# A change to a kernel

A Trainium2 kernel in raw Bass for eight cores. Each change is traced through the code before it is run; then its result is given, and at the end why.

## The inputs

From the reference program:

~~~python
D_MODEL = 2048
BATCH = 4
SEQ = 2048
DEPTH = 1
N_META = 16
S5_WIDTH = 1024
S5_GROUP = 16
S5_GROUPS = S5_WIDTH // S5_GROUP
S5_STATE = 64
N_DIR = 2
CONV_WIDTH = 1024
CONV_K = 3
FFN_HIDDEN = ((math.ceil(8 * D_MODEL / 3) + 255) // 256) * 256
IN_COLS = S5_WIDTH + 3 * CONV_WIDTH + 2 * D_MODEL
RMS_EPS = 1e-6
DT_MIN = 1e-3
DT_MAX = 1e-1
LAM_RE_MAX = -1e-4
kernel_name = 'hybrid_s5_shortconv_gated_encoder_block'
def setup_inputs(seed: int = 0) -> dict:
    key = jax.random.key(seed)
    ks = jax.random.split(key, 32)
    f32 = jnp.float32
    G, P, Q = S5_GROUPS, S5_STATE, S5_GROUP
    def nrm(k, shape, scale):
        return jax.random.normal(k, shape, f32) * scale
    x = nrm(ks[0], (BATCH, SEQ, D_MODEL), 1.0)
    meta = nrm(ks[1], (N_META, D_MODEL), 1.0)
    g_mix_pre = 1.0 + nrm(ks[2], (DEPTH, D_MODEL), 0.02)
    g_mix_post = 1.0 + nrm(ks[3], (DEPTH, D_MODEL), 0.02)
    g_ffn_pre = 1.0 + nrm(ks[4], (DEPTH, D_MODEL), 0.02)
    g_ffn_post = 1.0 + nrm(ks[5], (DEPTH, D_MODEL), 0.02)
    w_in = nrm(ks[6], (DEPTH, D_MODEL, IN_COLS), D_MODEL ** -0.5)
    gate_b = nrm(ks[7], (DEPTH, 2 * D_MODEL), 0.01)
    n_idx = jnp.arange(P, dtype=f32)
    lam_re = -0.5 + nrm(ks[8], (DEPTH, N_DIR, G, P), 0.01)
    lam_im = math.pi * n_idx + nrm(ks[9], (DEPTH, N_DIR, G, P), 0.01)
    log_dt = jax.random.uniform(ks[10], (DEPTH, N_DIR, G), f32,
                                math.log(DT_MIN), math.log(DT_MAX))
    b_re = nrm(ks[11], (DEPTH, N_DIR, G, P, Q), (2.0 * Q) ** -0.5)
    b_im = nrm(ks[12], (DEPTH, N_DIR, G, P, Q), (2.0 * Q) ** -0.5)
    c_re = nrm(ks[13], (DEPTH, N_DIR, G, Q, P), (2.0 * P) ** -0.5)
    c_im = nrm(ks[14], (DEPTH, N_DIR, G, Q, P), (2.0 * P) ** -0.5)
    d_skip = nrm(ks[15], (DEPTH, S5_WIDTH), 1.0)
    w_glu = nrm(ks[16], (DEPTH, S5_WIDTH, S5_WIDTH), S5_WIDTH ** -0.5)
    b_glu = nrm(ks[17], (DEPTH, S5_WIDTH), 0.01)
    w_s_up = nrm(ks[18], (DEPTH, S5_WIDTH, D_MODEL), S5_WIDTH ** -0.5)
    conv_w = nrm(ks[19], (DEPTH, CONV_K, CONV_WIDTH), CONV_K ** -0.5)
    conv_b = nrm(ks[20], (DEPTH, CONV_WIDTH), 0.01)
    w_c_up = nrm(ks[21], (DEPTH, CONV_WIDTH, D_MODEL), CONV_WIDTH ** -0.5)
    w_o = nrm(ks[22], (DEPTH, D_MODEL, D_MODEL), D_MODEL ** -0.5)
    w_ffn_in = nrm(ks[23], (DEPTH, D_MODEL, 2 * FFN_HIDDEN), D_MODEL ** -0.5)
    w_ffn_out = nrm(ks[24], (DEPTH, FFN_HIDDEN, D_MODEL), FFN_HIDDEN ** -0.5)
    return {'x': x, 'meta': meta, 'g_mix_pre': g_mix_pre, 'g_mix_post': g_mix_post,
            'g_ffn_pre': g_ffn_pre, 'g_ffn_post': g_ffn_post, 'w_in': w_in, 'gate_b': gate_b,
            'lam_re': lam_re, 'lam_im': lam_im, 'log_dt': log_dt, 'b_re': b_re, 'b_im': b_im,
            'c_re': c_re, 'c_im': c_im, 'd_skip': d_skip, 'w_glu': w_glu, 'b_glu': b_glu,
            'w_s_up': w_s_up, 'conv_w': conv_w, 'conv_b': conv_b, 'w_c_up': w_c_up,
            'w_o': w_o, 'w_ffn_in': w_ffn_in, 'w_ffn_out': w_ffn_out}
~~~

## The kernel

This version passes the check below. Parts that the changes do not touch are left out, as marked.

~~~python
import math
from contextlib import ExitStack
import numpy as np
import ml_dtypes
import concourse.bass as bass
import concourse.mybir as mybir
from concourse.ap import AP
from concourse.bass_utils import run_bass_kernel_spmd
F32 = mybir.dt.float32
BF16 = mybir.dt.bfloat16
I32 = mybir.dt.int32
ALU = mybir.AluOpType
AF = mybir.ActivationFunctionType
D = 2048
NTOK = 1024
NROW = 2080
NCH = 260
FFN = 5632
NFC = FFN // 128
TWO_PI = 2.0 * math.pi
SIN_S = 1.0 - 1e-5
NCORES = 8
# ... lines 23 to 28 stand in the diff
class Op:
    def __init__(self, idx, eng, fns, cost, deps, prio, dma, slot, table, lag):
        self.idx, self.eng, self.fns, self.cost, self.deps = idx, eng, fns, cost, deps
        self.prio, self.dma, self.slot, self.table, self.lag = prio, dma, slot, table, lag
        self.is_output = False
class Sched:
    ENG = ("pe", "act", "dve", "pool", "sp")
# ... lines 36 to 38 left out
    def __init__(self, nc, stack):
        self.nc, self.stack = nc, stack
        self.eng = {"pe": nc.tensor, "act": nc.scalar, "dve": nc.vector, "pool": nc.gpsimd, "sp": nc.sync}
        self.ops = []
        self.last_w, self.readers, self.seen = {}, {}, set()
        self.inherit, self.touch, self.tiles = {}, {}, []
        self.stream = "A"
        self.sub = None
    def tile(self, name, shape, dtype, addr):
        nbytes = int(np.prod(shape[1:])) * (2 if dtype == BF16 else 4)
        lo, hi = addr, addr + nbytes
        assert LO + hi <= HI, ("SBUF overflow", name, hi)
        assert name not in self.touch, name
        inh = set()
        for (n, a, b) in self.tiles:
            if a < hi and lo < b:
                inh |= self.touch[n]
                inh |= self.inherit[n]
        self.inherit[name] = inh
        self.touch[name] = set()
        self.tiles.append((name, lo, hi))
        return self.nc.alloc_sbuf_tensor_at(name, list(shape), dtype, offset=LO + addr)
    def add(self, eng, fns, cost, reads, writes, dma=None, slot=None, table=None, lag=0.0):
        idx = len(self.ops)
        deps = set()
        for k in list(reads) + list(writes):
            tn = k[0] if isinstance(k, tuple) else k
            if k not in self.seen:
                self.seen.add(k)
                deps |= self.inherit.get(tn, set())
            if tn in self.touch:
                self.touch[tn].add(idx)
        for k in reads:
            if k in self.last_w:
                deps.add(self.last_w[k])
            if isinstance(k, tuple) and k[0] == "ps":
                for r in self.readers.get(k, ()):
# ... lines 76 to 84 stand in the diff
            self.last_w[k] = idx
            self.readers[k] = []
        base = self.BASE_D[eng] if self.stream == "D" else self.BASE[self.stream]
        prio = (base + self.sub if self.sub is not None else base, idx)
        self.ops.append(Op(idx, eng, fns, cost, deps, prio, dma, slot, table, lag))
        return self.ops[-1]
    def order(self):
        n = len(self.ops)
        users = [[] for _ in range(n)]
        left = [0] * n
        for o in self.ops:
            left[o.idx] = len(o.deps)
            for d in o.deps:
                users[d].append(o.idx)
# ... lines 99 to 106 left out
        table = None
        out = []
        self.start_at = at
        while len(out) < n:
# ... lines 111 to 121 left out
            cost = o.cost
# ... lines 123 to 142 left out
    def emit(self):
# ... lines 144 to 149 left out
        def wait(e, src, val):
# ... lines 151 to 157 left out
            self.eng[e].wait_ge(sem[src] if src in cnt else dsem[src], val)
        for i in seq:
            o = self.ops[i]
            need = {}
            for d in o.deps:
                src, val = where[d]
                if need.get(src, 0) < val:
                    need[src] = val
            for src, val in sorted(need.items()):
                wait(o.eng, src, val)
            if o.dma is not None:
                if o.slot not in dsem:
                    dsem[o.slot] = self.stack.enter_context(self.nc.semaphore("d_" + o.slot))
                    dcnt[o.slot] = 0
                dcnt[o.slot] += 16
                o.fns[0](self.eng[o.eng]).then_inc(dsem[o.slot], 16)
                where[i] = (o.slot, dcnt[o.slot])
            else:
                for f in o.fns:
                    ins = f(self.eng[o.eng])
                cnt[o.eng] += 1
                ins.then_inc(sem[o.eng], 1)
                where[i] = (o.eng, cnt[o.eng])
        for o in self.ops:
# ... lines 182 to 189 stand in the diff
            return lambda e: e.matmul(o, lhsT=l, rhs=r, start=st, stop=sp)
        fns = [one(*it[:5]) for it in items]
        self.add("pe", fns, sum(max(0.06, it[5] / 2400.0 + 0.0025) for it in items), reads, writes, lag=lag)
    def transposes(self, items, reads, writes):
        def one(o, i, idn):
            return lambda e: e.transpose(out=o, in_=i, identity=idn)
        self.add("pe", [one(*it) for it in items], 0.08 * len(items), reads, writes)
    def act(self, out, in_, func, n, reads, writes, bias=0.0, scale=1.0, accum=None):
        ap = (not isinstance(bias, float)) + (not isinstance(scale, float))
        cost = 0.19 + 0.09 * ap + n / 1200.0 + (0.19 if accum is not None else 0.0)
        kw = {} if accum is None else {"accum_out": accum}
        if func == AF.Copy and isinstance(scale, float) and scale == 1.0:
            fn = lambda e: e.copy(out=out, in_=in_)
        elif isinstance(bias, float) and bias == 0.0:
            fn = lambda e: e.activation(out=out, in_=in_, func=func, scale=scale, **kw)
        else:
            fn = lambda e: e.activation(out=out, in_=in_, func=func, bias=bias, scale=scale, **kw)
        self.add("act", [fn], cost, reads, writes, table=TABLE_SET.get(func))
    def tt(self, out, a, b, op, n, reads, writes, f=1.0):
        self.add("dve", [lambda e: e.tensor_tensor(out=out, in0=a, in1=b, op=op)], (n * f + 151) / 960.0, reads, writes)
    def stt(self, out, in0, scalar, in1, op0, op1, n, reads, writes):
        self.add("dve", [lambda e: e.scalar_tensor_tensor(out=out, in0=in0, scalar=scalar, in1=in1, op0=op0, op1=op1)],
                 (n + 151) / 960.0, reads, writes)
    def ts(self, out, in0, s1, s2, op0, op1, n, reads, writes, f=0.5):
# ... lines 214 to 221 left out
    def copy(self, out, in_, n, reads, writes, f=1.0):
# ... lines 223 to 232 left out
        S = Sched(nc, stack)
# ... lines 234 to 237 left out
def _program(nc, S):
    def din(name, shape, dt=F32):
        return nc.dram_tensor(name, list(shape), dt, kind="ExternalInput").ap()
    def scratch(name, shape, dt):
        return nc.dram_tensor(name, list(shape), dt, kind="Internal").ap()
    xseq = din("xseq", [NROW, D])
    lam_d = din("lam", [128, 192])
    pB_d = din("pB", [8, 128, 512])
    vecs_d = din("vecs", [128, 136])
    cf_d = din("cf", [128, 1412])
    cb_d = din("cb", [128, 448], BF16)
    gains_d = din("gains", [4, 128, D])
    w_in = din("w_in", [64, 128, 16 * 128])
    w_glu = din("w_glu", [128, 8 * 1024])
    w_s_up = din("w_s_up", [16, 128, 8 * 128])
    w_c_up = din("w_c_up", [16, 128, 8 * 128])
    w_o = din("w_o", [4, 128, 16 * 512])
# ... lines 255 to 263 stand in the diff
    rr = {"s": 0, "d": 0, "all": 0}
    def bank(p):
        i = pools[p][rr[p] % len(pools[p])]
        rr[p] += 1
        return ps[i], ("ps", i)
    def flat(ap):
        n = len(ap.ap) - 1
        names = "abcdef"[:n]
        return ap.rearrange("p " + " ".join(names) + " -> p (" + " ".join(names) + ")")
    cb = S.tile("cb", [128, 448], BF16, 0)
    kpos = S.tile("kpos", [128, 260], F32, 896)
    vecs = S.tile("vecs", [128, 136], F32, 1952)
    hb = S.tile("hb", [128, 40], F32, 2496)
# ... lines 277 to 280 left out
    V_GB, V_BGLU, V_CW, V_CB, V_DSK = 0, 32, 40, 64, 72
    hT = S.tile("hT", [128, 16, 1026], BF16, 3072)
    XIN = [S.tile("xin%d" % i, [128, D], F32, 35904 + 8192 * i) for i in range(3)]
    gpre = S.tile("gpre", [128, D], F32, 60480)
    XS = [S.tile("xs%d" % i, [128, D], BF16, 68672 + 4096 * i) for i in range(2)]
    wus = S.tile("wus", [128, 8, 16, 128], BF16, 76864)
    hTf = S.tile("hTf", [128, 16, 512], BF16, 109632)
# ... lines 288 to 294 stand in the diff
        slot = "xin%d" % (i % 3)
        if kind == "edge":
            S.dma("sp", xb[0:16, :], xseq[0:16, :], 131072, slot, writes=[key + (0,)])
            S.dma("sp", xb[16:32, :], xseq[NROW - 16:NROW, :], 131072, slot, writes=[key + (1,)])
# ... lines 299 to 310 stand in the diff
        kind, t = tiles[i]
        P = 32 if kind == "edge" else 128
        xb, xk = XIN[i % 3], [("xin%d" % (i % 3), 0), ("xin%d" % (i % 3), 1)]
        xs, sk = XS[i % 2], ("xs%d" % (i % 2),)
        sc, ck = small[0:P, i:i + 1], ("small", i)
        S.act(xs[0:P, :], xb[0:P, :], AF.Square, D, xk, [sk, ck], accum=sc)
        S.act(sc, sc, AF.Sqrt, 1, [ck], [ck], bias=1e-6, scale=1.0 / D)
        S.recip(sc, sc, [ck], [ck])
        S.stt(xs[0:P, :], xb[0:P, :], sc, gpre[0:P, :], ALU.mult, ALU.mult, D, xk + [ck, "gpre"], [sk])
    def trans(i):
        kind, t = tiles[i]
        xs, sk = XS[i % 2], ("xs%d" % (i % 2),)
        if kind == "edge":
            pb, pk = bank("d")
# ... lines 325 to 330 left out
        for h in range(2):
            pb, pk = bank("d")
# ... lines 333 to 335 left out
            src = pv.rearrange("p (a b) -> p a b", a=8)
            if kind == "own":
                dst, dk = hT[:, 8 * h:8 * h + 8, 128 * t:128 * t + 128], ("hT", t)
            else:
                dst, dk = hTf[:, 8 * h:8 * h + 8, 128 * (t % 4):128 * (t % 4) + 128], ("hTf", t % 4)
            if h == 0:
                S.act(dst, src, AF.Copy, 1024, [pk], [dk + (h,)])
            else:
# ... lines 344 to 361 stand in the diff
        S.copy(dst, src, 128, ["uedge"], [("ubuf", m, 2) for m in range(8)])
    norm(0)
    for i in range(len(tiles)):
        if i + 1 < len(tiles):
            norm(i + 1)
# ... lines 367 to 398 stand in the diff
    (s_lr, s_dt, s_ldt, s_th, s_zr, s_zi, s_den, s_t1, s_t2, s_t3, s_rho, s_phi) = range(12)
    def sv(i):
        return sm[:, i, :]
    def sk(i):
        return ("sm", i)
    NT = 18 * 64
    def range_reduce(r, x, q, n, keys):
        rk, xk, qk = keys
# ... lines 407 to 420 left out
    S.act(SS, T1, AF.Sin, NT, [K_[4]], [K_[2]], scale=SIN_S)
# ... lines 422 to 451 left out
    S.tt(m8(WI), t1v, t2v, ALU.add, 512, [K_[4], K_[5]], [("wtab", 1)])
    S.act(sv(s_rho), EE[:, 1024:1088], AF.Copy, 64, [K_[1]], [sk(s_rho)])
    S.ts(sv(s_t1), sv(s_th), 8.0, 2 * TWO_PI, ALU.mult, ALU.add, 64, [sk(s_th)], [sk(s_t1)])
    range_reduce(sv(s_phi), sv(s_t1), qi[:, 0:64], 64, (sk(s_phi), sk(s_t1), "qi"))
# ... lines 456 to 467 stand in the diff
        cc = lambda i: mk(pB[:, i, :], [[16, 8], [0, 8], [1, 16]])
        aa = lambda v: mk(v, [[1, 8], [64, 8], [0, 16]], off=8 * b)
        v4 = lambda v: v.rearrange("p (a b c) -> p a b c", a=8, b=8)
        ta, tb = PT[:, 0, :], PT[:, 1, :]
        ka, kb = ("ptmp", 0), ("ptmp", 1)
        w0, w1 = ("wtab", 0), ("wtab", 1)
        m1 = lambda i: flat(M1[p][:, i, :, :])
# ... lines 475 to 488 left out
    def prep2(b):
# ... lines 490 to 492 left out
        for d in range(2):
            bs = [bank("s") for _ in range(2)]
            items = []
# ... lines 496 to 503 left out
            for hh in range(2):
                mkey = ("Mst%d" % p, d, hh)
                dst = Mst[p][:, d, hh, :, :]
# ... lines 507 to 509 left out
            items = []
            for gq in range(4):
                n = 4 * d + gq
                for ri in range(2):
                    for hh in range(2):
                        r0, r1 = 64 * hh, 64 * hh + 64
                        items.append((bs[hh][0][:, 128 * gq + 64 * ri:128 * gq + 64 * ri + 64], Wt[r0:r1, ri, n, :],
                                      I2b[r0:r1, :], True, True, 64))
# ... lines 518 to 541 stand in the diff
        n0 = b * 8 + d * 4
        for gq in range(4):
            S.act(tA[:, gq * NP:(gq + 1) * NP], kpos[:, 0:NP], AF.Copy, NP, ["kpos", sk(s_phi)], [("trA", gq)], scale=sm[:, s_phi, n0 + gq:n0 + gq + 1])
        TK = [("trA", gq) for gq in range(4)]
        S.ts(tB[:, 0:W], tA[:, 0:W], 1.0 / TWO_PI, None, ALU.mult, None, W, TK, ["trB"])
        S.stt(tA[:, 0:W], tB[:, 0:W], -TWO_PI, tA[:, 0:W], ALU.mult, ALU.add, W, TK + ["trB"], TK)
        S.act(SN[d][:, W:2 * W], tA[:, 0:W], AF.Sin, W, TK, [("SN%d" % d, 1)], scale=SIN_S)
# ... lines 549 to 555 left out
    def scan_stage(b, d):
        p = b % 2
        NP = NPOS[d]
        W = 4 * NP
        n0 = b * 8 + d * 4
        for gq in range(4):
            bs = [bank("s") for _ in range(2)]
            items = []
# ... lines 564 to 569 left out
            for ri in range(2):
                S.act(Xt[:, ri * W + gq * NP:ri * W + (gq + 1) * NP], bs[ri][0][:, 0:NP], AF.Copy, NP, [bs[ri][1], sk(s_rho)], [("Xt", ri, gq)],
                      scale=sm[:, s_rho, n0 + gq:n0 + gq + 1])
# ... lines 573 to 584 left out
        cs = mk(CO[d][:], [[0, 2], [NP, 4], [1, 128]], off=k0)
# ... lines 586 to 591 left out
    def out_stage(b):
        p = b % 2
        for g8 in range(8):
# ... lines 595 to 597 left out
        items = []
# ... lines 599 to 616 left out
        go, gk = GO[b % 2], "go%d" % (b % 2)
        S.act(flat(go[:]), flat(yt[:]), AF.Gelu_apprx_tanh, 1024, [("yt", 0), ("yt", 1)], [gk])
        S.dma("sp", g_d[b], flat(go[:]), 262144, gk, reads=[gk], writes=[("g_d", b)])
    S.sub = 0
    prep1(0)
    prep2(0)
    S.sub = 9
# ... lines 624 to 626 left out
    for b in range(8):
        S.sub = 10 * (b + 1)
# ... lines 629 to 635 left out
        if b + 2 < 8:
            S.sub = 10 * (b + 1) + 15
            prep1(b + 2)
            prep2(b + 2)
# ... lines 640 to 648 stand in the diff
        ring[0] += 1
        S.dma("pool", flat(WR_[i][:, 0:k, :]), src, k * 65536, "wr%d" % i, writes=[("wr%d" % i,)])
        return WR_[i], ("wr%d" % i,)
    HT = [("hT", t, h) for t in range(8) for h in range(2)]
    HALO = [("hT", 8), ("hT", 9)]
# ... lines 654 to 661 stand in the diff
            for (lo, hi) in S3:
                pb, pk = bank("d")
                S.mms([(pb[:, 0:hi - lo], wb[:, k, :], hT[:, k, lo:hi], k == 0, k == 15, hi - lo) for k in range(16)],
                      [wk] + HT + HALO, [pk])
                for (a, z, c) in xmap(lo, hi):
                    src, dst, n = pb[:, a - lo:z - lo], xcs[:, c:c + z - a], z - a
                    key = ("xcs", lo, a)
                    if s == 0:
                        S.act(dst, src, AF.Copy, n, [pk], [key])
# ... lines 671 to 682 stand in the diff
            S.mms([(pb[:, 0:512], wb[:, k, :], hT[:, k, cs], k == 0, k == 15, 512) for k in range(16)], [wk] + HT, [pk])
            S.tt(cv[:, j, cs], pb[:], vv[:, cs], ALU.mult, 512, [pk, "vv"], [("cv", j, blk)])
    CV = [[("cv", j, blk) for j in range(8)] for blk in range(2)]
    TC = [S.tile("tc%d" % i, [128, 512], F32, 48192 + 2048 * i) for i in range(2)]
    YS = [S.tile("ys%d" % i, [128, 512], F32, 52352 + 2048 * i) for i in range(2)]
    for m in range(16):
        wc, wck = wload(w_c_up[m], 8)
        wg, wgk = wload(w_in[48 + m])
        for blk in range(2):
            cs = slice(512 * blk, 512 * blk + 512)
            pc, pck = bank("d")
            S.mms([(pc[:], wc[:, k, :], cv[:, k, cs], k == 0, k == 7, 512) for k in range(8)], [wck] + CV[blk], [pck])
            pg, pgk = bank("d")
# ... lines 696 to 717 stand in the diff
            pb, pk = bank("all")
            S.mms([(pb[:], wgl[:, k, 128 * m:128 * m + 128], gT2[:, k, 512 * blk:512 * blk + 512], k == 0, k == 7, 512) for k in range(8)],
# ... lines 720 to 745 stand in the diff
        for kq in range(4):
            S.dma("pool", flat(wo[:, nb, 4 * kq:4 * kq + 4, :]), w_o[nb][:, 2048 * kq:2048 * kq + 2048], 1048576, "wo%d" % nb,
                  reads=[("mgd", max(0, 4 * nb + kq - 2), 0)], writes=[("wo", nb, kq)])
    gpost = S.tile("gpost", [128, D], F32, 162880)
    gfpre = S.tile("gfpre", [128, D], F32, 171072)
    S.dma("sp", gpost[:], gains_d[1], 1048576, "gpost", writes=["gpost"])
# ... lines 752 to 754 left out
    XG = [S.tile("xg%d" % i, [128, D], BF16, 203840 + 4096 * i) for i in range(2)]
# ... lines 756 to 759 left out
        S.act(dst, src, AF.Sqrt, 1, srck, [dk], bias=bias, scale=1.0 / D)
        S.recip(dst, dst, [dk], [dk])
    for t in range(8):
        os_, ok = OS[t % 2], "os%d" % (t % 2)
        xg, xk = XG[t % 2], ("xg%d" % (t % 2),)
        S.dma("sp", xr[:], xseq[16 + 128 * t:144 + 128 * t, :], 1048576, "xr", writes=["xr"])
        for nb in range(4):
            pb, pk = bank("all")
# ... lines 768 to 776 left out
        S.stt(os_[:], os_[:], r1, xr[:], ALU.mult, ALU.add, D, OK + [r1k, "xr"], OK)
        S.dma("sp", hs_d[128 * t:128 * t + 128, :], os_[:], 1048576, ok, reads=OK, writes=[("hs_d", t)])
        S.act(xg[:], os_[:], AF.Square, D, OK, [xk, r2k], accum=r2)
        rnorm(r2, r2k, r2, [r2k], 1e-6)
        S.stt(xg[:], os_[:], r2, gfpre[:], ALU.mult, ALU.mult, D, OK + [r2k, "gfpre"], [xk])
        for h in range(2):
            pb, pk = bank("all")
            pv = pb[:].bitcast(BF16)
            S.transposes([(pv[:, k * 128:(k + 1) * 128], xg[:, (8 * h + k) * 128:(8 * h + k + 1) * 128], identb) for k in range(8)],
                         [xk, "cb"], [pk])
            src = pv.rearrange("p (a b) -> p a b", a=8)
            dst = hN[:, 8 * h:8 * h + 8, 128 * t:128 * t + 128]
            if h == 0:
                S.act(dst, src, AF.Copy, 1024, [pk], [("hN", t, h)])
            else:
                S.copy(dst, src, 1024, [pk], [("hN", t, h)], f=0.5)
    WF = [S.tile("wf%d" % i, [128, 16, 128], BF16, 35904 + 4096 * i) for i in range(5)]
    SG = [S.tile("sgt%d" % i, [128, 512], F32, 56384 + 2048 * i) for i in range(4)]
    agr = S.tile("agr", [128, NFC, NTOK], BF16, 64576)
# ... lines 796 to 802 left out
    for mi in range(NFC):
        wg, wgk = fload(w_fi[mi])
        wu, wuk = fload(w_fi[NFC + mi])
        for blk in range(2):
            cs = slice(512 * blk, 512 * blk + 512)
            pg, pgk = bank("all")
            S.mms([(pg[:], wg[:, k, :], hN[:, k, cs], k == 0, k == 15, 512) for k in range(16)], [wgk] + HN[blk], [pgk])
            pu, puk = bank("all")
            S.mms([(pu[:], wu[:, k, :], hN[:, k, cs], k == 0, k == 15, 512) for k in range(16)], [wuk] + HN[blk], [puk])
            ti = (2 * mi + blk) % 4
# ... lines 813 to 832 stand in the diff
    for nb in range(4):
        for kc in range(4):
            S.dma("pool", flat(WFO[kc][:]), w_fo[4 * kc + nb], 11 * 262144, "wfo%d" % kc,
                  reads=[("agr", 14 + 6 * kc, 0)] if nb == 0 else [], writes=[("wfo%d" % kc,)])
            if nb == 3:
                continue
            if kc == 0:
                bs = [(ps[t], ("ps", t)) for t in range(8)]
            for t in range(8):
# ... lines 842 to 849 stand in the diff
        evac(t, 3, pb, pk)
# ... lines 851 to 862 stand in the diff
    cb = np.zeros((128, 448), np.float32)
    cb[:, 0:128] = np.eye(128)
    cb[:, 128:192] = np.concatenate([np.eye(64), np.eye(64)], 0)
    cb[:, 192:320] = (jj >= ii)
    cb[:, 320:448] = (ii >= jj)
    expo = np.zeros((18, 8, 2, 4), np.float32)
# ... lines 869 to 871 left out
    expo[16], expo[17] = 8, 1
    cf = np.concatenate([expo.reshape(-1), np.arange(NCH, dtype=np.float32)])
    return np.ascontiguousarray(np.broadcast_to(cf[None, :], (128, 1412))), cb.astype(ml_dtypes.bfloat16)
def _blocks(w, n):
    k, c = w.shape[0] // 128, w.shape[1] // n
    return np.ascontiguousarray(np.asarray(w).reshape(k, 128, c, n).transpose(2, 1, 0, 3)).reshape(c, 128, k * n)
def _core_inputs(inp, b, half, shared):
# ... lines 879 to 889 stand in the diff
    src = [np.asarray(inp[k])[0] for k in ("lam_re", "lam_im", "log_dt", "b_re", "b_im", "c_re", "c_im")]
    for d in range(2):
        o = od[d]
# ... lines 893 to 904 left out
    vecs = np.zeros((128, 136), np.float32)
# ... lines 906 to 913 left out
    vecs[:, 72:136] = np.tile(np.asarray(inp["d_skip"][0]).reshape(64, 16).T, (8, 1))
# ... lines 915 to 918 left out
def kernel(**inputs):
    inp = {k: np.asarray(v) for k, v in inputs.items()}
    cf, cb = _consts()
    gains = np.stack([np.broadcast_to(inp[k][0][None, :], (128, D)) for k in ("g_mix_pre", "g_mix_post", "g_ffn_pre", "g_ffn_post")]).astype(np.float32)
    shared = {
# ... lines 924 to 927 left out
        "w_ffn_out": np.concatenate([_blocks(inp["w_ffn_out"][0][1408 * i:1408 * i + 1408], 512) for i in range(4)], 0),
    }
    in_maps = [_core_inputs(inp, c // 2, c % 2, shared) for c in range(NCORES)]
    if "nc" not in _NC_CACHE:
        _NC_CACHE["nc"] = build_nc()
    nc = _NC_CACHE["nc"]
# ... lines 934 to 940 stand in the diff
            out[c // 2, 1024:] = o[::-1]
    return out
~~~

## The check

Each version is built for the chip and then run in the instruction-level simulator with its race detector on. The run must end, and the outputs must be finite and agree with the reference within bounds. A version can fail by a data race, a semaphore race, a deadlock, NaN or inf, wrong values, a read of memory that it has not written, or a refusal by the build. The simulator fills memory that was never written with NaN and refuses most reads of bytes that still belong to an earlier tile.

## Change 1, to the kernel above

~~~diff
--- before.py
+++ after.py
@@ -23,6 +23,7 @@
 LO = 16512
 HI = 229376
 NPOS = (130, 258)
+EARLY = (1, 3, 5, 7, 9, 11)
 TABLE_SET = {AF.Sqrt: "sqrt", AF.Exp: "exp", AF.Gelu_apprx_tanh: "gelu", AF.Sin: "silu", AF.Tanh: "silu", AF.Silu: "silu"}
 def mk(v, dims, off=0):
     return AP(v.tensor, v.offset + off, [list(v.ap[0])] + [list(d) for d in dims])
@@ -76,9 +77,10 @@
                     if self.ops[r].eng != eng:
                         deps.add(r)
         for k in writes:
-            if k in self.last_w:
+            rd = self.readers.get(k, ())
+            deps.update(rd)
+            if k in self.last_w and not rd:
                 deps.add(self.last_w[k])
-            deps.update(self.readers.get(k, ()))
         for k in reads:
             self.readers.setdefault(k, []).append(idx)
         for k in writes:
@@ -182,8 +184,8 @@
             if o.is_output:
                 wait("sp", o.slot, 16)
         self.n_sems = len(dsem) + len(cnt)
-    def dma(self, q, out, in_, nbytes, slot, reads=(), writes=(), is_output=False):
-        o = self.add(q, [lambda e: e.dma_start(out=out, in_=in_)], 1.0 if q == "pool" else 0.1, reads, writes, dma=nbytes, slot=slot)
+    def dma(self, q, out, in_, nbytes, slot, reads=(), writes=(), is_output=False, lag=0.0):
+        o = self.add(q, [lambda e: e.dma_start(out=out, in_=in_)], 1.0 if q == "pool" else 0.4, reads, writes, dma=nbytes, slot=slot, lag=lag)
         o.is_output = is_output
     def mms(self, items, reads, writes, lag=0.0):
         def one(o, l, r, st, sp):
@@ -255,9 +257,10 @@
     w_fi = din("w_ffn_in", [88, 128, 16 * 128])
     w_fo = din("w_ffn_out", [16, 128, 11 * 512])
     out_d = nc.dram_tensor("out", [NTOK, D], F32, kind="ExternalOutput").ap()
-    u_d = scratch("u_d", [8, 128, 8 * NCH], BF16)
+    u_d = scratch("u_d", [2, 8, 128, 8 * 130], BF16)
     g_d = scratch("g_d", [8, 128, 8 * 128], BF16)
     yc_d = scratch("yc_d", [16, 128, NTOK], F32)
+    gs_d = scratch("gs_d", [16, 128, NTOK], F32)
     hs_d = scratch("hs_d", [NTOK, D], F32)
     ps = [nc.alloc_psum_tensor("ps%d" % i, [128, 512], F32) for i in range(8)]
     pools = {"s": [0, 1, 2, 3], "d": [4, 5, 6, 7], "all": list(range(8))}
@@ -288,7 +291,7 @@
     ubuf = S.tile("ubuf", [128, 8, 8, 130], BF16, 126016)
     uedge = S.tile("uedge", [128, 8, 32], BF16, 142656)
     hTe = S.tile("hTe", [128, 16, 32], BF16, 143168)
-    tiles = [("own", t) for t in range(8)] + [("edge", 0)] + [("far", t) for t in range(8)]
+    tiles = [("own", t) for t in range(4)] + [("edge", 0)] + [("own", t) for t in range(4, 8)] + [("far", t) for t in range(8)]
     def load_x(i):
         kind, t = tiles[i]
         xb, key = XIN[i % 3], ("xin%d" % (i % 3),)
@@ -299,12 +302,17 @@
         else:
             r0 = 16 + 128 * t + (1024 if kind == "far" else 0)
             S.dma("sp", xb[:], xseq[r0:r0 + 128, :], 1048576, slot, writes=[key + (0,), key + (1,)])
+    expo = S.tile("expo", [128, 18 * 64], F32, 159808)
+    lam = S.tile("lam_s", [128, 192], F32, 207552)
     for i in range(3):
         load_x(i)
         if i == 0:
             S.dma("sp", cb[:], cb_d, 114688, "cb", writes=["cb"])
             S.dma("sp", gpre[:], gains_d[0], 1048576, "gpre", writes=["gpre"])
+            S.dma("sp", lam[:], lam_d, 98304, "lam", writes=["lam_s"])
+            S.dma("sp", expo[:], cf_d[:, 0:1152], 589824, "expo", writes=["expo"])
             S.dma("sp", vecs[:], vecs_d, 69632, "vecs", writes=["vecs"])
+            S.dma("sp", kpos[:], cf_d[:, 1152:1412], 133120, "kpos", writes=["kpos"])
     for m in range(8):
         S.dma("pool", flat(wus[:, m, :, :]), w_in[m], 1048576, "wus%d" % m, writes=[("wus", m)])
     def norm(i):
@@ -344,18 +352,19 @@
                 S.copy(dst, src, 1024, [pk], [dk + (h,)], f=0.5)
         if kind == "far" and t == 0:
             S.copy(hT[:, :, 1025:1026], hTf[:, :, 0:1], 16, [("hTf", 0, 0), ("hTf", 0, 1)], [("hT", 9)])
-    def uproj(src, keys, blk, off):
+    def uproj(src, keys, blk, far):
+        off = 0 if far else 2
         for m in range(8):
             pb, pk = bank("d")
             S.mms([(pb[:, 0:512], wus[:, m, k, :], src[:, k, :], k == 0, k == 15, 512) for k in range(16)],
                   [("wus", m)] + keys, [pk])
-            S.act(mk(ubuf[:, m, :, :], [[130, 8], [1, 64]], off=off + 64 * blk), mk(pb[:], [[1, 8], [8, 64]]), AF.Copy, 512,
+            S.act(ubuf[:, m, 4 * blk:4 * blk + 4, off:off + 128], pb[:].rearrange("p (j n) -> p j n", j=4), AF.Copy, 512,
                   [pk], [("ubuf", m, blk)])
-    def uout(far):
-        for m in range(8):
-            dst = u_d[m].rearrange("p (j n) -> p j n", j=8)[:, :, 130 * far:130 * far + 130]
-            S.dma("sp", dst, ubuf[:, m, :, :], 266240, "uo%d" % (m % 4), reads=[("ubuf", m, 0), ("ubuf", m, 1), ("ubuf", m, 2)],
-                  writes=[("u_d", m, far)])
+            if blk == 1:
+                uout(m, far)
+    def uout(m, far):
+        S.dma("act", u_d[far, m], flat(ubuf[:, m, :, :]), 266240, "uo%d" % (m % 4), reads=[("ubuf", m, 0), ("ubuf", m, 1), ("ubuf", m, 2)],
+              writes=[("u_d", m, far)])
     def uedge_copy(far):
         src = mk(uedge[:], [[32, 8], [1, 8], [8, 2]], off=16 * far)
         dst = mk(ubuf[:], [[1040, 8], [130, 8], [1, 2]], off=128 * far)
@@ -367,32 +376,26 @@
         if i + 3 < len(tiles):
             load_x(i + 3)
         trans(i)
-        if i in (3, 7):
-            blk = i // 4
-            uproj(hT[:, :, 512 * blk:512 * blk + 512], [("hT", t, h) for t in range(4 * blk, 4 * blk + 4) for h in range(2)], blk, 2)
-        if i == 8:
+        if i in (3, 8):
+            blk = 0 if i == 3 else 1
+            uproj(hT[:, :, 512 * blk:512 * blk + 512], [("hT", t, h) for t in range(4 * blk, 4 * blk + 4) for h in range(2)], blk, 0)
+        if i == 4:
             pb, pk = bank("d")
             for m in range(8):
                 S.mms([(pb[:, 32 * m:32 * m + 32], wus[:, m, k, :], hTe[:, k, :], k == 0, k == 15, 32) for k in range(16)],
                       [("wus", m), "hTe"], [pk])
             S.copy(flat(uedge[:]), pb[:, 0:256], 256, [pk], ["uedge"])
             uedge_copy(0)
-            uout(0)
+        if i == 8:
             uedge_copy(1)
         if i in (12, 16):
-            uproj(hTf[:, :, :], [("hTf", t, h) for t in range(4) for h in range(2)], (i - 12) // 4, 0)
-    uout(1)
+            uproj(hTf[:, :, :], [("hTf", t, h) for t in range(4) for h in range(2)], (i - 12) // 4, 1)
     S.stream = "S"
     tbK = S.tile("tbK", [128, 2, 18 * 64], F32, 146496)
     wtab = S.tile("wtab", [128, 2, 8 * 64], F32, 155712)
-    expo = S.tile("expo", [128, 18 * 64], F32, 159808)
-    sm = S.tile("sm", [128, 16, 64], F32, 172096)
-    TT = [S.tile("tt%d" % i, [128, 18 * 64], F32, 176192 + 4608 * i) for i in range(6)]
-    qi = S.tile("qi", [128, 18 * 64], I32, 176192 + 4608 * 6)
-    lam = S.tile("lam_s", [128, 192], F32, 211072)
-    S.dma("sp", lam[:], lam_d, 98304, "lam", writes=["lam_s"])
-    S.dma("sp", expo[:], cf_d[:, 0:1152], 589824, "expo", writes=["expo"])
-    S.dma("sp", kpos[:], cf_d[:, 1152:1412], 133120, "kpos", writes=["kpos"])
+    sm = S.tile("sm", [128, 16, 64], F32, 208320)
+    TT = [S.tile("tt%d" % i, [128, 18 * 64], F32, 172672 + 4608 * i) for i in range(6)]
+    qi = S.tile("qi", [128, 18 * 64], I32, 172672 + 4608 * 6)
     halfpi = small[:, 63:64]
     S.memset(halfpi, math.pi / 2, [], [("small", 63)])
     LRE, LIM, LDT = lam[:, 0:64], lam[:, 64:128], lam[:, 128:192]
@@ -456,12 +459,12 @@
     S.ts(hb[:], vecs[:, 0:40], 0.5, None, ALU.mult, None, 40, ["vecs"], ["hb"])
     PT = S.tile("ptmp", [128, 2, 1024], F32, 159808)
     Wt = S.tile("Wt", [128, 2, 8, 128], BF16, 168000)
-    M1 = [S.tile("M1_%d" % i, [128, 2, 8, 128], BF16, 176192 + 4096 * i) for i in range(2)]
-    Mst = [S.tile("Mst%d" % i, [128, 2, 2, 4, 128], BF16, 184384 + 4096 * i) for i in range(2)]
-    Vst = [S.tile("Vst%d" % i, [128, 2, 2, 4, 128], BF16, 192576 + 4096 * i) for i in range(2)]
-    tA = S.tile("trA", [128, 1032], F32, 200768)
-    tB = S.tile("trB", [128, 1032], I32, 204896)
-    pB = S.tile("pB", [128, 4, 128], F32, 209024)
+    M1 = [S.tile("M1_%d" % i, [128, 2, 8, 128], BF16, 172672 + 4096 * i) for i in range(2)]
+    Mst = [S.tile("Mst%d" % i, [128, 2, 2, 4, 128], BF16, 180864 + 4096 * i) for i in range(2)]
+    Vst = [S.tile("Vst%d" % i, [128, 2, 2, 4, 128], BF16, 189056 + 4096 * i) for i in range(2)]
+    tA = S.tile("trA", [128, 1032], F32, 197248)
+    tB = S.tile("trB", [128, 1032], I32, 201376)
+    pB = S.tile("pB", [128, 4, 128], F32, 205504)
     def prep1(b):
         p = b % 2
         S.dma("sp", flat(pB[:]), pB_d[b], 262144, "pB", writes=["pB"])
@@ -518,24 +521,25 @@
             S.mms(items, WK + ["cb"], [bs[0][1], bs[1][1]])
             for hh in range(2):
                 S.act(flat(Vst[p][:, d, hh, :, :]), bs[hh][0][:], AF.Copy, 512, [bs[hh][1]], [("Vst%d" % p, d, hh)])
-    UB = [S.tile("Ub%d" % i, [128, 8, NCH], BF16, 56448 + 4160 * i) for i in range(2)]
-    Xt = S.tile("Xt", [128, 2064], F32, 81152)
-    Pt = S.tile("Pt", [128, 2064], F32, 81152 + 8256)
-    Qt = S.tile("Qt", [128, 2064], F32, 81152 + 16512)
-    CO = [S.tile("CO0", [128, 520], F32, 105920), S.tile("CO1", [128, 1032], F32, 108000)]
-    SN = [S.tile("SN0", [128, 1040], F32, 112128), S.tile("SN1", [128, 2064], F32, 116288)]
-    RH = [S.tile("RH0", [128, 520], F32, 124544), S.tile("RH1", [128, 1032], F32, 126624)]
-    Gt = S.tile("Gt", [128, 2, 2, 4, 128], BF16, 130752)
-    yt = S.tile("yt", [128, 8, 128], F32, 134848)
-    GO = [S.tile("go%d" % i, [128, 8, 128], BF16, 138944 + 2048 * i) for i in range(2)]
+    UB = [S.tile("Ub%d" % i, [128, 8, NCH], BF16, 57408 + 4160 * i) for i in range(2)]
+    Xt = S.tile("Xt", [128, 2064], F32, 82112)
+    Pt = S.tile("Pt", [128, 2064], F32, 82112 + 8256)
+    Qt = S.tile("Qt", [128, 2064], F32, 82112 + 16512)
+    CO = [S.tile("CO0", [128, 520], F32, 106880), S.tile("CO1", [128, 1032], F32, 108960)]
+    SN = [S.tile("SN0", [128, 1040], F32, 113088), S.tile("SN1", [128, 2064], F32, 117248)]
+    RH = [S.tile("RH0", [128, 520], F32, 125504), S.tile("RH1", [128, 1032], F32, 127584)]
+    Gt = S.tile("Gt", [128, 2, 2, 4, 128], BF16, 131712)
+    yt = S.tile("yt", [128, 8, 128], F32, 135808)
+    GO = [S.tile("go%d" % i, [128, 8, 128], BF16, 139904 + 2048 * i) for i in range(2)]
     def load_u(b):
         ub = UB[b % 2]
-        for j in range(8):
-            src = u_d[b].rearrange("(g c) (j n) -> j c g n", g=8, j=8)[j]
-            S.dma("sp", ub[16 * j:16 * j + 16, :, :], src, 66560, "ub%d" % (b % 2), reads=[("u_d", b, 0), ("u_d", b, 1)],
-                  writes=[("Ub%d" % (b % 2), j)])
+        for far in range(2):
+            for j in range(8):
+                src = u_d[far, b].rearrange("(g c) (j n) -> j c g n", g=8, j=8)[j]
+                S.dma("sp", ub[16 * j:16 * j + 16, :, 130 * far:130 * far + 130], src, 33280, "ub%d%d" % (far, b % 2), reads=[("u_d", b, far)],
+                      writes=[("Ub%d" % (b % 2), j, far)])
     def ukeys(b):
-        return [("Ub%d" % (b % 2), j) for j in range(8)]
+        return [("Ub%d" % (b % 2), j, far) for j in range(8) for far in range(2)]
     def trig(b, d):
         NP = NPOS[d]
         W = 4 * NP
@@ -640,9 +644,9 @@
     S.sub = None
     S.stream = "D"
     WR_ = [S.tile("wr%d" % i, [128, 16, 128], BF16, 35904 + 4096 * i) for i in range(3)]
-    xcs = S.tile("xcs", [128, 1026], F32, 48192)
-    vv = S.tile("vv", [128, NTOK], F32, 52352)
-    cv = S.tile("cv", [128, 8, NTOK], BF16, 64768)
+    xcs = S.tile("xcs", [128, 1280], F32, 48192)
+    vv = S.tile("vv", [128, NTOK], F32, 53312)
+    cv = S.tile("cv", [128, 8, NTOK], BF16, 65728)
     ring = [0]
     def wload(src, k=16):
         i = ring[0] % 3
@@ -654,8 +658,8 @@
     S3 = [(0, 342), (342, 684), (684, 1026)]
     def xmap(lo, hi):
         if hi <= 1024:
-            return [(lo, hi, lo + 1)]
-        return [(lo, 1024, lo + 1), (1024, 1025, 0), (1025, 1026, 1025)]
+            return [(lo, hi, lo + 128)]
+        return [(lo, 1024, lo + 128), (1024, 1025, 0), (1025, 1026, 1279)]
     for j in range(8):
         for s in (0, 2):
             wb, wk = wload(w_in[8 + 8 * s + j])
@@ -671,12 +675,15 @@
                     else:
                         S.tt(dst, dst, src, ALU.mult, n, [pk, key], [key])
         ZK = [("xcs", lo, a) for (lo, hi) in S3 for (a, z, c) in xmap(lo, hi)]
+        S.act(xcs[:, 1:128], xcs[:, 1024:1151], AF.Copy, 127, ZK, [("xcs", "lo")])
+        S.act(xcs[:, 1152:1279], xcs[:, 129:256], AF.Copy, 127, ZK, [("xcs", "hi")])
+        ZK += [("xcs", "lo"), ("xcs", "hi")]
         w0, w1, w2 = [vecs[:, V_CW + 8 * q + j:V_CW + 8 * q + j + 1] for q in range(3)]
         cbias = vecs[:, V_CB + j:V_CB + j + 1]
         wb, wk = wload(w_in[16 + j])
-        S.act(vv[:], xcs[:, 1:1025], AF.Identity, NTOK, ZK + ["vecs"], ["vv"], bias=cbias, scale=w1)
+        S.act(vv[:], xcs[:, 128:1152], AF.Identity, NTOK, ZK + ["vecs"], ["vv"], bias=cbias, scale=w1)
         S.stt(vv[:], xcs[:, 0:1024], w0, vv[:], ALU.mult, ALU.add, NTOK, ZK + ["vv", "vecs"], ["vv"])
-        S.stt(vv[:], xcs[:, 2:1026], w2, vv[:], ALU.mult, ALU.add, NTOK, ZK + ["vv", "vecs"], ["vv"])
+        S.stt(vv[:], xcs[:, 256:1280], w2, vv[:], ALU.mult, ALU.add, NTOK, ZK + ["vv", "vecs"], ["vv"])
         for blk in range(2):
             cs = slice(512 * blk, 512 * blk + 512)
             pb, pk = bank("d")
@@ -696,22 +703,31 @@
             S.mms([(pg[:], wg[:, k, :], hT[:, k, cs], k == 0, k == 15, 512) for k in range(16)], [wgk] + HT, [pgk])
             S.act(TC[blk][:], pg[:], AF.Tanh, 512, [pgk, "hb"], ["tc%d" % blk], bias=hb[:, 16 + m:17 + m], scale=0.5)
             S.stt(YS[blk][:], TC[blk][:], 1.0, pc[:], ALU.add, ALU.mult, 512, ["tc%d" % blk, pck], ["ys%d" % blk])
-            S.dma("sp", yc_d[m][:, cs], YS[blk][:], 262144, "ys%d" % blk, reads=["ys%d" % blk], writes=[("yc_d", m, blk)])
+            S.dma("sp", yc_d[m][:, cs], YS[blk][:], 262144, "ys%d" % blk, reads=["ys%d" % blk], writes=[("yc_d", m, blk)], lag=4.0)
+    for m in EARLY:
+        wg, wgk = wload(w_in[32 + m])
+        for blk in range(2):
+            cs = slice(512 * blk, 512 * blk + 512)
+            pg, pgk = bank("d")
+            S.mms([(pg[:], wg[:, k, :], hT[:, k, cs], k == 0, k == 15, 512) for k in range(16)], [wgk] + HT, [pgk])
+            S.act(YS[blk][:], pg[:], AF.Tanh, 512, [pgk, "hb"], ["ys%d" % blk], bias=hb[:, m:m + 1], scale=0.5)
+            S.dma("sp", gs_d[m][:, cs], YS[blk][:], 262144, "ys%d" % blk, reads=["ys%d" % blk], writes=[("gs_d", m, blk)], lag=4.0)
     S.stream = "M"
-    wgl = S.tile("wgl", [128, 8, 1024], BF16, 146496)
+    wgl = S.tile("wgl", [128, 8, 1024], BF16, 144000)
     for kq in range(2):
         S.dma("pool", flat(wgl[:, 4 * kq:4 * kq + 4, :]), w_glu[:, 4096 * kq:4096 * kq + 4096], 2097152, "wgl%d" % kq, writes=[("wgl", kq)])
-    gT = S.tile("gT", [128, 8, 8, 128], BF16, 130112)
+    gT = S.tile("gT", [128, 8, 8, 128], BF16, 160384)
     for b in range(8):
         for g8 in range(8):
             src = g_d[b].rearrange("(i c) (g n) -> g c i n", i=8, g=8)[g8]
-            S.dma("sp", gT[16 * g8:16 * g8 + 16, b, :, :], src, 32768, "gT%d" % (b % 4), reads=[("g_d", b)], writes=[("gT", b, g8)])
+            S.dma("sp" if b < 7 or g8 % 2 else "act", gT[16 * g8:16 * g8 + 16, b, :, :], src, 32768, "gT%d" % b, reads=[("g_d", b)], writes=[("gT", b, g8)])
     GK = [("gT", b, g8) for b in range(8) for g8 in range(8)]
     g3 = S.tile("g3", [128, 8, NTOK], BF16, 179264)
     YR = [S.tile("yr%d" % i, [128, NTOK], F32, 195648 + 4096 * i) for i in range(4)]
     WM = [S.tile("wm%d" % i, [128, 24, 128], BF16, 35904 + 6144 * i) for i in range(3)]
     TS = [S.tile("tsm%d" % i, [128, 512], F32, 54336 + 2048 * i) for i in range(4)]
     mgd = S.tile("mgd", [128, 16, NTOK], BF16, 64576)
+    GS = [S.tile("gs%d" % i, [128, NTOK], F32, 162880 + 4096 * i) for i in range(2)]
     gT2 = gT[:].rearrange("p b i n -> p b (i n)")
     for m in range(8):
         for blk in range(2):
@@ -720,26 +736,35 @@
                   [("wgl", 0), ("wgl", 1)] + GK, [pk])
             ti = (2 * m + blk) % 4
             S.act(TS[ti][:], pb[:], AF.Tanh, 512, [pk, "hb"], ["tsm%d" % ti], bias=hb[:, 32 + m:33 + m], scale=0.5)
-            S.stt(mk(g3[:, m, :], [[1, 4], [8, 128]], off=4 * blk), TS[ti][:].rearrange("p (i n) -> p i n", i=4), 1.0,
-                  gT[:, m, 4 * blk:4 * blk + 4, :], ALU.add, ALU.mult, 512, ["tsm%d" % ti] + GK, [("g3", m, blk)])
+            S.stt(g3[:, m, 512 * blk:512 * blk + 512], TS[ti][:], 1.0, gT2[:, m, 512 * blk:512 * blk + 512], ALU.add, ALU.mult, 512,
+                  ["tsm%d" % ti] + GK, [("g3", m, blk)])
     G3 = [("g3", m, blk) for m in range(8) for blk in range(2)]
     for m in range(16):
         wi = m % 3
         wb, wk = WM[wi], "wm%d" % wi
         S.dma("pool", flat(wb[:, 0:8, :]), w_s_up[m], 524288, wk + "s", writes=[(wk, 0)])
-        S.dma("pool", flat(wb[:, 8:24, :]), w_in[32 + m], 1048576, wk + "g", writes=[(wk, 1)])
         yr, yk = YR[m % 4], ("yr%d" % (m % 4),)
+        if m in EARLY:
+            gi = EARLY.index(m) % 2
+            gs, gk = GS[gi], ("gs%d" % gi,)
+            S.dma("sp", gs[:], gs_d[m], 524288, "gs%d" % gi, reads=[("gs_d", m, 0), ("gs_d", m, 1)], writes=[gk])
+        else:
+            S.dma("pool", flat(wb[:, 8:24, :]), w_in[32 + m], 1048576, wk + "g", writes=[(wk, 1)])
         S.dma("sp", yr[:], yc_d[m], 524288, "yr%d" % (m % 4), reads=[("yc_d", m, 0), ("yc_d", m, 1)], writes=[yk])
         for blk in range(2):
             cs = slice(512 * blk, 512 * blk + 512)
-            pg, pgk = bank("all")
-            S.mms([(pg[:], wb[:, 8 + k, :], hT[:, k, cs], k == 0, k == 15, 512) for k in range(16)], [(wk, 1)] + HT, [pgk])
+            ti = (2 * m + blk) % 4
+            t, tk = TS[ti], "tsm%d" % ti
+            if m in EARLY:
+                src, sk_ = gs[:, cs], gk
+            else:
+                pg, pgk = bank("all")
+                S.mms([(pg[:], wb[:, 8 + k, :], hT[:, k, cs], k == 0, k == 15, 512) for k in range(16)], [(wk, 1)] + HT, [pgk])
+                S.act(t[:], pg[:], AF.Tanh, 512, [pgk, "hb"], [tk], bias=hb[:, m:m + 1], scale=0.5)
+                src, sk_ = t[:], tk
             pc, pck = bank("all")
             S.mms([(pc[:], wb[:, k, :], g3[:, k, cs], k == 0, k == 7, 512) for k in range(8)], [(wk, 0)] + G3, [pck])
-            ti = (2 * m + blk) % 4
-            t, tk = TS[ti], "tsm%d" % ti
-            S.act(t[:], pg[:], AF.Tanh, 512, [pgk, "hb"], [tk], bias=hb[:, m:m + 1], scale=0.5)
-            S.stt(t[:], t[:], 1.0, pc[:], ALU.add, ALU.mult, 512, [tk, pck], [tk])
+            S.stt(t[:], src, 1.0, pc[:], ALU.add, ALU.mult, 512, [sk_, pck], [tk])
             S.stt(mgd[:, m, cs], t[:], 0.5, yr[:, cs], ALU.mult, ALU.add, 512, [tk, yk], [("mgd", m, blk)])
     wo = S.tile("wo", [128, 4, 16, 512], BF16, 97344)
     for nb in range(4):
@@ -813,20 +838,22 @@
             S.act(SG[ti][:], pg[:], AF.Silu, 512, [pgk], ["sgt%d" % ti])
             S.tt(agr[:, mi, cs], pu[:], SG[ti][:], ALU.mult, 512, [puk, "sgt%d" % ti], [("agr", mi, blk)])
     WFO = [S.tile("wfo%d" % i, [128, 11, 512], BF16, 154688 + 11264 * i) for i in range(4)]
-    gp2 = S.tile("gp2", [128, D], F32, 199744)
-    S.dma("sp", gp2[:], gains_d[3], 1048576, "gp2", writes=["gp2"])
+    gp2a = S.tile("gp2a", [128, 1536], F32, 199744)
+    gp2b = S.tile("gp2b", [128, 512], F32, 205888)
+    S.dma("sp", gp2a[:], gains_d[3][:, 0:1536], 786432, "gp2a", writes=["gp2a"])
+    S.dma("sp", gp2b[:], gains_d[3][:, 1536:2048], 262144, "gp2b", writes=["gp2b"])
     facc = S.tile("facc", [128, 8, 1536], F32, 3072)
-    hs = S.tile("hs", [128, D], F32, 52224)
+    HSA = [S.tile("hsa0", [128, 1536], F32, 52224), None]
+    HSB = [S.tile("hsb0", [128, 512], F32, 58368), S.tile("hsb1", [128, 512], F32, 209280)]
     STG = [S.tile("stg%d" % i, [128, 512], F32, 60416 + 2048 * i) for i in range(2)]
     fs = S.tile("fs", [128, 48], F32, 208000)
     sqj = S.tile("sqj", [128, 512], BF16, 208256)
     def evac(t, nb, pb, pk):
         S.act(sqj[:], pb[:], AF.Square, 512, [pk], ["sqj", ("fs", t, nb)], accum=fs[:, 4 * t + nb:4 * t + nb + 1])
         if nb < 3:
-            dst, dk = facc[:, t, 512 * nb:512 * nb + 512], ("facc", t, nb)
+            S.tt(facc[:, t, 512 * nb:512 * nb + 512], pb[:], gp2a[:, 512 * nb:512 * nb + 512], ALU.mult, 512, [pk, "gp2a"], [("facc", t, nb)])
         else:
-            dst, dk = STG[t % 2][:], "stg%d" % (t % 2)
-        S.tt(dst, pb[:], gp2[:, 512 * nb:512 * nb + 512], ALU.mult, 512, [pk, "gp2"], [dk])
+            S.tt(STG[t % 2][:], pb[:], gp2b[:], ALU.mult, 512, [pk, "gp2b"], ["stg%d" % (t % 2)])
     def fomm(t, kc, pb, pk):
         S.mms([(pb[:], agr[:, 11 * kc + k, 128 * t:128 * t + 128], WFO[kc][:, k, :], kc == 0 and k == 0, kc == 3 and k == 10, 512)
                for k in range(11)], [("wfo%d" % kc,)] + [("agr", 11 * kc + k, t // 4) for k in range(11)], [pk])
@@ -842,8 +869,15 @@
                 fomm(t, kc, *bs[t])
                 if kc == 3:
                     evac(t, nb, *bs[t])
+    HSA[1] = S.tile("hsa1", [128, 1536], F32, 199744)
+    def load_h(t):
+        i = t % 2
+        S.dma("sp", HSA[i][:], hs_d[128 * t:128 * t + 128, 0:1536], 786432, "hsa%d" % i, reads=[("hs_d", t)], writes=["hsa%d" % i])
+        S.dma("sp", HSB[i][:], hs_d[128 * t:128 * t + 128, 1536:2048], 262144, "hsb%d" % i, reads=[("hs_d", t)], writes=["hsb%d" % i])
+    load_h(0)
+    load_h(1)
     for t in range(8):
-        S.dma("sp", hs[:], hs_d[128 * t:128 * t + 128, :], 1048576, "hs", reads=[("hs_d", t)], writes=["hs"])
+        i = t % 2
         pb, pk = ps[t], ("ps", t)
         for kc in range(4):
             fomm(t, kc, pb, pk)
@@ -851,12 +885,17 @@
         r, rk = fs[:, 32 + t:33 + t], ("fs", 32 + t)
         S.rsum(r, fs[:, 4 * t:4 * t + 4], [("fs", t, nb) for nb in range(4)], [rk])
         rnorm(r, rk, r, [rk], 1e-6)
-        sgk, st = "stg%d" % (t % 2), STG[t % 2]
-        FK = [("facc", t, nb) for nb in range(3)]
-        S.stt(facc[:, t, :], facc[:, t, :], r, hs[:, 0:1536], ALU.mult, ALU.add, 1536, FK + [rk, "hs"], FK)
-        S.dma("sp", out_d[128 * t:128 * t + 128, 0:1536], facc[:, t, :], 786432, "out0", reads=FK, is_output=True)
-        S.stt(st[:], st[:], r, hs[:, 1536:2048], ALU.mult, ALU.add, 512, [sgk, rk, "hs"], [sgk])
-        S.dma("sp", out_d[128 * t:128 * t + 128, 1536:2048], st[:], 262144, "out1", reads=[sgk], is_output=True)
+        rows = slice(128 * t, 128 * t + 128)
+        for c in range(3 if t == 7 else 1):
+            lo, hi = (512 * c, 512 * c + 512) if t == 7 else (0, 1536)
+            FK = [("facc", t, nb) for nb in range(lo // 512, hi // 512)]
+            S.stt(facc[:, t, lo:hi], facc[:, t, lo:hi], r, HSA[i][:, lo:hi], ALU.mult, ALU.add, hi - lo, FK + [rk, "hsa%d" % i], FK)
+            S.dma("act" if c == 1 else "sp", out_d[rows, lo:hi], facc[:, t, lo:hi], 512 * (hi - lo), "out%d" % c, reads=FK, is_output=True)
+        sgk, st = "stg%d" % i, STG[i]
+        S.stt(st[:], st[:], r, HSB[i][:], ALU.mult, ALU.add, 512, [sgk, rk, "hsb%d" % i], [sgk])
+        S.dma("act" if t == 7 else "sp", out_d[rows, 1536:2048], st[:], 262144, "outb%d" % i, reads=[sgk], is_output=True)
+        if t + 2 < 8:
+            load_h(t + 2)
 def _consts():
     r = np.arange(128)
     ii, jj = r[:, None] // 16, r[None, :] // 16
@@ -879,11 +918,12 @@
     x = np.asarray(inp["x"])[b]
     meta = np.asarray(inp["meta"])
     z16 = np.zeros((16, D), np.float32)
+    perm = lambda r: r.reshape(128, 8, D).transpose(1, 0, 2).reshape(1024, D)
     if half == 0:
-        xseq = np.concatenate([meta, x[:1024], x[1024:], z16], 0)
+        xseq = np.concatenate([meta, perm(x[:1024]), perm(x[1024:]), z16], 0)
         od = (0, 1)
     else:
-        xseq = np.concatenate([z16, x[1024:][::-1], x[:1024][::-1], meta[::-1]], 0)
+        xseq = np.concatenate([z16, perm(x[1024:][::-1]), perm(x[:1024][::-1]), meta[::-1]], 0)
         od = (1, 0)
     lam = np.zeros((128, 3, 8, 2, 4), np.float32)
     pB = np.zeros((8, 128, 4, 2, 4, 16), np.float32)
@@ -934,7 +974,7 @@
     res = run_bass_kernel_spmd(nc, in_maps, core_ids=list(range(NCORES)))
     out = np.zeros((4, 2048, D), np.float32)
     for c in range(NCORES):
-        o = np.asarray(res.results[c]["out"])
+        o = np.asarray(res.results[c]["out"]).reshape(8, 128, D).transpose(1, 0, 2).reshape(NTOK, D)
         if c % 2 == 0:
             out[c // 2, :1024] = o
         else:
~~~

### Trace

1. Hunks in order.
- `EARLY` names six gate blocks.
- `add`: a write depends on the readers of its key, and on `last_w` only if there are none.
- `dma`: new cost and `lag`.
- DRAM: `u_d` becomes [2,8,128,1040]; `gs_d` is new.
- Tile order: own 0-3, edge, own 4-7, far. `expo`, `lam`, `kpos` load early.
- `uproj` writes j-major `ubuf`. `uout(m, far)` moves from queue sp to act, on slots `uo0..uo3`.
- `sm`, `TT`, `qi`, `M1`..`pB` and `UB`..`GO` move.
- `load_u` is split by `far`, on slots `ub00..ub11`.
- Conv: `xcs` has 1280 columns and two wrap copies.
- EARLY tanh blocks go through `YS` and `gs_d`, and return in `GS`.
- `wgl` and `gT` move; `gT7` uses sp and act.
- Tail: `gp2a/gp2b`, `HSA/HSB`, and outputs on sp and act.
- Host: `perm` and its inverse.

2. Does dropping `last_w` lose an edge? A reader takes `deps.add(self.last_w[k])`, and `self.readers[k] = []` clears old readers at each write. Every listed reader therefore follows the last writer, and waiting for it covers that writer. The reads are appended after the write loop, so an op does not depend on itself. Closed.

3. Does the token order agree? `perm` sends token 8n+j to row 128j+n. With `blk`=0 the 512 columns are j=0..3, n=0..127, written to `ubuf[:, m, 0:4, off:off+128]`; `blk`=1 gives j=4..7. Own data has `off`=2 with edge groups at 0 and 1. Far data has `off`=0 with edge groups at 128 and 129. `g3` now takes `gT2` contiguously, in the same order as `hT`. The host's `reshape(8, 128, D).transpose(1, 0, 2)` inverts `perm`, and `o[::-1]` follows for the second half. Closed.

4. Conv halos. Token (j,n) sits at column 128+128j+n. For j=0 the previous token is (7,n-1), column 1024+n-1; `xcs[1:128] <- xcs[1024:1151]` gives it, and column 0 is the edge. For j=7 the next token is (0,n+1), column 129+n; `xcs[1152:1279] <- xcs[129:256]` gives it, and 1279 holds hT column 1025. That column comes from `hTf[:, :, 0:1]`, the first far token. The wrap copies read `ZK`, and the three vv operations read ZK with both wrap keys. The next j's writes wait for those readers. Closed.

5. Who writes before the first read in the new tile order? i=3 has own 0..3. At i=4 the edge fills `uedge`, and `uedge_copy(0)` writes key 2. i=8 has own 4..7 and sends far 0, then `uedge_copy(1)` waits for those DMAs as readers of key 2. i=12 and i=16 complete the far halves. Closed.

6. Space, in bytes against HI-LO = 212864. `expo` ends at 164416. `TT` runs 172672..200320 and `qi` ends at 204928. `lam` 207552..208320, `sm` ends at 212416. `M1` 172672, `Mst` 180864, `Vst` 189056, `tA` 197248, `tB` 201376, `pB` 205504..207552 abut. `UB` ends at 65728, where `cv` starts; `cv` ends at 82112, where `Xt` starts. `GO` ends at 144000, where `wgl` starts; `wgl` ends at 160384, where `gT` starts. In the tail `gp2b` ends at 207936, `fs` 208000..208192, `sqj` ends at 209280, `hsb1` at 211328. All fit, and real overlaps take `inherit` edges.

7. `HSA[1]` reuses the bytes of `gp2a`. It is created after the nb<3 passes and inherits their touches; nb=3 reads only `gp2b`. `load_h(t+2)` waits for the `stt` readers of t. Closed.

8. `GS` overlaps `gT`. Its first DMA inherits every toucher of `gT`, the g3 operations included. `EARLY.index(m) % 2` alternates 0,1,0,1,0,1. `hb[:, m:m+1]` is the bias the M stream uses for `w_in[32+m]`. `gs_d` is written under the keys that are read. Closed.

9. Mixed slots. `gT7` gets eight increments, 128 in all, and each consumer takes all `GK` keys, so it needs the maximum. `outb1` has t=1,3,5 on sp and t=7 on act; the t=7 evacuation writes `stg1` only after the t=5 output, a reader of it. Closed.

10. The act queue now sends `ubuf`, whose last writer is also on act. Does the DMA wait for it? The dependency is formed by the key; the body of `wait` is left out, so nothing more can be said.

11. The `uo` slots. `"uo%d" % (m % 4)` gives `uo0` to m=0 and m=4. Far 0 adds 16+16 and far 1 adds 16+16, which makes 64. Between far 0 and far 1, `uedge_copy(1)` waits for every far-0 DMA. Far-1 DMAs read key 2, which `uedge_copy(1)` writes; the baseline of 32 is then settled before far-1 DMAs start.

12. Within far 1, does anything order m=0 and m=4? By its keys the m=4 DMA depends on `ubuf` keys 4, not on DMA 0. Per m a projection is 16 matmuls of 512 columns, about 3.5 µs by the code's cost, so DMA 4 comes about 14 µs after DMA 0. `load_u(0)` needs only `("u_d", 0, 0)` and `("u_d", 0, 1)`. `UB` at 57408..65728 overlaps `XIN[2]` and `gpre`, finished by the last norm, and not `ubuf`. So `load_u(0)` can be placed well before DMA 4, with the wait `uo0 >= 48`.

13. Before the change both the store and the load were on sp. If the load was emitted before store 4, sp had to pass the wait before it could issue store 4, so only store 0 could supply 33..48. Now the wait stands on sp and store 4 is issued by act, and no printed edge makes act wait for sp there. Unless something on act waits for store 0 first, increments of store 4 can count towards 48 while store 0 is unfinished. The Trainium skill's DMA page says this of two DMAs in flight on one semaphore, and says that completion is not FIFO per issuing engine. The same question stands for `load_u(1)` with m=5 on `uo1`.

14. Could the helper close it? The final `wait("sp", o.slot, 16)` on a slot with eight outputs suggests that the left-out helper may raise a DMA wait to the count issued so far. That gives 64 if store 4 is emitted first, but still 48 if the load comes first, as the times of step 12 suggest. The printed DMA branch puts only dependency waits before an issue. The emission order depends on left-out scheduler lines, so the fault is likely and not certain.

15. Weighing. Data order, halos, space and write dependencies close. The riskiest place is the move of `uout` to the act queue with two m sharing a slot, read across queues by `load_u`. The forecast is a semaphore race on `uo0`. A pass remains possible if the emission order raises the wait to 64, or if the detector accepts the queue's own order.

Verdict before the run: it fails with a semaphore race (chance of passing: 42 in 100).

### Result

The version failed with a data race.

~~~text
RaceCondition: Single-core race (core 0)
READ(gT_109) without proper synchronization with prior op WRITE(gs0_123) that updates d_gs0 to 16, but this READ only waited on d_gs0 >= 0. The prior op is SDMA packets on HWDGE queue of SP (qSPDynamicHW) engines 0,1,2,3,4,5,6,7,8,9,10,11,12,13,14,15 (#276 on engine 0).
Prior Instruction I-7271 :  SP DMACopy out=[dt.float32@gs0_123_set:[[1024, 128], [1, 1024]]] in=[dt.float32@gs_d_set+131072:[[1024, 128], [1, 1024]]] queue=qSPDynamicHW mode=Copy oob_is_err=True cce_op=AluOpType.bypass single_packet=False ant_dge_precooked=True  update:S[d_gs0]+=16
Current Instruction I-7256 :  PE Matmult out=[dt.float32@ps0_set:[[512, 128], [1, 512]]] in=[dt.bfloat16@gT_109_set+1024:[[8192, 128], [1, 512]], dt.bfloat16@wgl_108_set+1024:[[8192, 128], [1, 128]]] start_tensor_calc=False stop_tensor_calc=False tile_size=(128, 128) tile_position=(0, 0) 
~~~

## Trying a fix

The message pairs the prior op, the SP load I-7271 of `gs0`, with the PE matmul I-7256. Offset +1024 in both `gT` and `wgl` is m=0, blk=0, k=1. That matmul reads `gT` bytes 162432..163456, and `gs0` starts at 162880. `S.tile` copies `self.touch[n]` when it is called, and the added `GS` line stands before the GLU loop. `GS` therefore inherits the loads of `gT` but none of the loop's matmuls or `stt` reads, so step 8 closes wrongly. The load needs edges from those readers. Creating `GS` after the loop supplies them all through `inherit`, and the addresses stay. The other reused bytes in the printed lines, `HSA[1]` over `gp2a` and `wo` over `wgl` and `gT`, are already created after their last users are added.

~~~diff
--- before.py
+++ after.py
@@ -728,5 +728,4 @@
     TS = [S.tile("tsm%d" % i, [128, 512], F32, 54336 + 2048 * i) for i in range(4)]
     mgd = S.tile("mgd", [128, 16, NTOK], BF16, 64576)
-    GS = [S.tile("gs%d" % i, [128, NTOK], F32, 162880 + 4096 * i) for i in range(2)]
     gT2 = gT[:].rearrange("p b i n -> p b (i n)")
     for m in range(8):
@@ -740,4 +739,5 @@
                   ["tsm%d" % ti] + GK, [("g3", m, blk)])
     G3 = [("g3", m, blk) for m in range(8) for blk in range(2)]
+    GS = [S.tile("gs%d" % i, [128, NTOK], F32, 162880 + 4096 * i) for i in range(2)]
     for m in range(16):
         wi = m % 3
~~~

Both `GS` loads now wait for every GLU reader of `gT`, so the reported pair is ordered. The new edges point only to earlier ops and cannot close a cycle; addresses and the semaphore count stay the same. The `uo0` doubt of steps 12 to 14 concerns work well before this matmul and was not what the run reported. A second fault could still show in the later tail or in the values, but the slots and overlaps recounted there hold. Chance of passing: 85 in 100.

The patched version passed the check.

The pass confirms that the late-created `GS` lets the version run clean. It does not settle the `uo` slots on a chip, where the patched version was not run. The patch cures the fault and gives up no part of the change; the waits it adds are for users of `gT`, a tile that really overlaps both `GS` tiles. They go by whole tiles, so a few `g3` operations, such as those of m=7, are waited for although they read only bytes of `gT` outside `GS`. The two reuses that the try names are not the only other ones in the printed lines: `TS` over `YS` and `mgd` over `cv`, for example, are also created after their last users. One correction: "Both `GS` loads" should read the first load into each `GS` tile, since `EARLY` has six entries.

## Why change 1 failed

The deciding rule is in the printed `tile()`: `inh |= self.touch[n]` copies the touchers when the tile is created, not when it is first written. The keys of `GS` and `gT` differ, so only that copy could link the load to the readers. Before the change there was no `GS`. The next printed tile at 162880, `gpost`, is created after the readers.

A chip could be harmed too: the Trainium skill's architecture page calls unsynchronised concurrent access to the same memory a real hazard, and if the load lands first, gate data is read as `gT`. No chip run was made.

The trace in hindsight. Step 8 went wrong: it took inheritance as if it were resolved at the first use. Step 7 applied the creation-time rule correctly to `HSA[1]`, created after its readers. Step 6's "real overlaps take `inherit` edges" was too broad for the same reason, and step 15's statement that the write dependencies close was false.

Steps 11 to 14 named another suspect, the shared `uo` slots with stores on act. The patched version leaves those lines as they were, and neither run reported a race there. The body of `wait` and much of the ordering loop are left out, so whether anything protects the slots is not shown. Ranking that suspicion first was unsupported, and the pass does not settle it for a chip.

To carry over. When a new tile overlaps an older one and dependencies are snapshotted at the allocation call, check that every earlier reader and writer of the overlapping bytes has been added before that call, not merely before the new tile's first write, unless some other edge already orders it before that write.
